# A change to a kernel

A Trainium2 kernel in raw Bass. Each change is traced through the code before it is run; then its result is given, and at the end why.

## The inputs

From the reference program:

~~~python
D_MODEL = 1024
BATCH = 1
SEQ = 256
DEPTH = 2
CHUNK = 64
D_MIX = D_MODEL
POOL_WINDOWS = (2, 4, 8, 16)
N_POOL_GROUPS = len(POOL_WINDOWS)
D_POOL = D_MIX // 4
POOL_GC = D_POOL // N_POOL_GROUPS
D_SGU = D_MIX // 2
SGU_HEADS = 4
SGU_HD = D_SGU // SGU_HEADS
SGU_BLOCK = 128
D_CONV = D_MIX - D_POOL - D_SGU
CONV_W = 3
D_IN = D_POOL + 2 * D_SGU + 3 * D_CONV
SPLITS = (D_POOL, D_POOL + D_SGU, D_POOL + 2 * D_SGU, D_POOL + 2 * D_SGU + D_CONV, D_POOL + 2 * D_SGU + 2 * D_CONV)
D_FF = (7 * D_MODEL) // 2
N_EXPERTS = 8
TOP_K = 2
N_DENSE = (DEPTH + 1) // 2
N_MOE = DEPTH // 2
EPS = 1e-6
Q_BLOCK = 128
D_MIX_2 = D_MODEL
N_HEADS = 8
QK_NOPE = 64
QK_ROPE = 32
QK_DIM = QK_NOPE + QK_ROPE
V_DIM = 64
Q_LORA = 384
KV_LORA = 256
ATTN_W = N_HEADS * V_DIM
CONV_W_2 = D_MIX_2 - ATTN_W
CONV_K = 31
D_FF_2 = 2816
ROPE_THETA = 10000.0
IN_COLS = Q_LORA + KV_LORA + QK_ROPE + 2 * CONV_W_2
_drawn_inputs = setup_inputs
def setup_inputs(seed=0):
    out = dict(first_inputs(seed))
    for name, value in second_inputs(seed + 1).items():
        if name != "x":
            out[name + "_2"] = value
    return out
def setup_inputs(seed=0):
    import zlib
    import numpy as np
    out = dict(_drawn_inputs(seed))
    spreads = {}
    factors = {'sgu_ln_b': 2.846,
     'router_b': 3.614,
     'ffn1_norm_2': 4.349,
     'mix_norm_2': 4.208,
     'q_latent_norm_2': 8.0,
     'kv_latent_norm_2': 8.0,
     'q_norm_2': 8.0,
     'k_norm_2': 8.0,
     'conv_ln_g_2': 4.111,
     'conv_ln_b_2': 4.411,
     'ffn2_norm_2': 5.109}
    for name, (base, spread) in spreads.items():
        noise = np.random.default_rng([zlib.crc32(name.encode()), seed]).standard_normal(out[name].shape)
        drawn = base * np.exp(spread * noise) if base else spread * noise
        out[name] = __import__('jax').numpy.asarray(drawn.astype(out[name].dtype))
    for name, factor in factors.items():
        out[name] = (out[name] * factor).astype(out[name].dtype)
    return out
~~~

## The kernel

This version passes the check below. Parts that the changes do not touch are left out, as marked.

~~~python
from contextlib import ExitStack
import numpy as np
import concourse.bass as bass
from concourse import mybir
F32 = mybir.dt.float32
F32R = mybir.dt.float32r
I32 = mybir.dt.int32
ACT = mybir.ActivationFunctionType
ALU = mybir.AluOpType
AX = mybir.AxisListType.X
P = 128
T = 256
TT = T // P
D = 1024
KD = D // P
F1 = 3584
F2 = 2816
FW = 256
NE = 8
# ... lines 20 to 22 left out
EPS = 1e-6
# ... lines 24 to 26 left out
SH = 4
CW = 3
# ... lines 29 to 34 stand in the diff
SCALE = float(QK) ** -0.5
THETA = 10000.0
# ... lines 37 to 61 left out
def plan():
    stages = []
    at = dict(B=0, S=0, M=0, W=0, F=0)
    def stage(kind, layer, pieces, steps=0, **more):
        stages.append(dict(kind=kind, layer=layer, Q=len(stages), **at, **more))
# ... lines 67 to 91 left out
    for st in plan():
# ... lines 93 to 107 left out
def build(nc, A, rope, hide, out):
    stages = plan()
    with ExitStack() as ctx:
# ... lines 111 to 115 left out
        lo = nc.alloc_sbuf_tensor_at("lo", [P, RING, PIECE], F32R, offset=nc.sbuf_base - 4 * RING * PIECE)
        hi = sb("hi", [P, HRING, PIECE], F32R)
        x = sb("x", [P, TT, D])
# ... lines 119 to 124 stand in the diff
        last_hl = nc.alloc_sbuf_tensor_at("last_hl", [P, 2, T], F32R, offset=nc.sbuf_base - 2 * 4 * 2 * T)
        last_hh = nc.alloc_sbuf_tensor_at("last_hh", [P, 2, T], F32R, offset=nc.sbuf_base - 4 * 2 * T)
# ... lines 127 to 129 left out
        ident = sb("ident", [P, P])
        ones = sb("ones", [P, P])
        before = sb("before", [P, P])
        slots = sb("slots", [P, P])
        zeros = sb("zeros", [P, 512], F32R)
        earlier = sb("earlier", [P, NE, NE])
# ... lines 136 to 138 left out
        rbc = sb("rbc", [P, T])
# ... lines 140 to 142 left out
        gains = sb("gains", [P, D])
# ... lines 144 to 154 left out
        ssq = sb("ssq", [P, 16])
        var = sb("var", [P, 16])
        std = sb("std", [P, 16])
        rstd = sb("rstd", [P, 16])
# ... lines 159 to 171 left out
        sel = sb("sel", [P, TT, NE])
# ... lines 173 to 178 left out
        most = sb("most", [P, 1])
# ... lines 180 to 223 left out
        upad = s3("upad", [P, 4, CPAD + T])
        acc = s3("acc", [P, 4, T])
# ... lines 226 to 243 left out
        banks = ctx.enter_context(nc.psum_tensor("banks", [P, 8, 512], F32))
        bank = [banks[:, i, :] for i in range(8)]
# ... lines 246 to 249 left out
        R_BANK = 5
# ... lines 251 to 271 left out
        main = Ring("")
        again = Ring("spill_")
        x_loaded = [sem(f"x_loaded{t}") for t in range(TT)]
        gain_in = sem("gain_in")
        down_part = sem("down_part")
        x_done = sem("x_done")
        ssq_done = sem("ssq_done")
        var_done = sem("var_done")
# ... lines 280 to 282 left out
        rb_turned = sem("rb_turned")
        rbc_done = sem("rbc_done")
# ... lines 285 to 292 left out
        chain = sem("chain")
# ... lines 294 to 297 left out
        def ev(name):
            if name not in E:
                E[name] = sem(name)
            return E[name]
# ... lines 302 to 316 left out
        def post_before(st):
            p = stages[st["Q"] - 1] if st["Q"] else None
            return p if p and p["kind"] == "post" else None
        wide_gains = [A["norm2_g"][1]] + [gain_of(p) for p in posts]
        def col(name, i, n=1):
            tile, at = where[name]
            return chan[:, tile, at + i:at + i + n]
        def after(st):
            return next((n for n in stages[st["Q"] + 1:] if n["kind"] != "post"), None)
        def weights_of(st):
            l = st["layer"]
            if st["kind"] == "ffn1":
                return A["ffn_w_gate"], A["ffn_w_up"], A["ffn_w_down"]
            w = "ffn1" if st["kind"] == "ffn2a" else "ffn2"
            return A[f"{w}_w_gate_2"][l], A[f"{w}_w_up_2"][l], A[f"{w}_w_down_2"][l]
        HALVES = ((0, 0), (0, 1), (1, 0), (1, 1))
# ... lines 333 to 339 stand in the diff
        Y_BANKS = (4, 0, 1, 5)
        def by_group(s):
# ... lines 342 to 406 left out
        def _(sp):
# ... lines 408 to 439 left out
        def act_hi(act, S, c, i, n=PIECE):
# ... lines 441 to 448 left out
        def act_round_h(act, S, t, turned0=0):
# ... lines 450 to 514 left out
        def act_norm(act, st):
            M, post = st["M"], post_before(st)
# ... lines 517 to 519 left out
            for k in range(KD):
# ... lines 521 to 523 left out
                nc.scalar.activation(xh[:, k, :], bank[TURN[k // 2]][:, k % 2 * T:(k % 2 + 1) * T], ACT.Copy,
                                     scale=col(("gain", M), k)).then_inc(xh_done, 1)
            if not M:
                act_hi(act, main, st["B"] + 1, 0)
            for t in range(TT):
                if M:
                    act.wait_ge(x_done, 4 * M)
                else:
                    act.wait_ge(x_loaded[t], 16)
                nc.scalar.activation(junk[:, t, :], x[:, t, :], ACT.Square,
                                     accum_out=ssq[:, t:t + 1]).then_inc(ssq_done, 1)
            if post:
                for t in range(TT):
                    act.wait_ge(ev("xg_done"), TT * post["layer"] + t + 1)
                    act.wait_ge(ssq_done, TT * M + t + 1)
                    nc.scalar.activation(junk[:, t, :], xn[:, t, :], ACT.Square,
                                         accum_out=ssq[:, 2 + t:3 + t]).then_inc(ev("post_ssq"), 1)
                act.wait_ge(ev("post_var"), post["layer"] + 1)
                nc.scalar.activation(std[:, 2:4], var[:, 2:4], ACT.Sqrt).then_inc(ev("post_std"), 1)
# ... lines 543 to 545 left out
            act.wait_ge(var_done, M + 1)
            nc.scalar.activation(std[:, 0:2], var[:, 0:2], ACT.Sqrt).then_inc(std_done, 1)
        def act_last_norm(act):
            nc.scalar.preload_act_table(ACT.Sqrt)
            for t in range(TT):
                act.wait_ge(x_done, 4 * len(real))
                nc.scalar.activation(junk[:, t, :], x[:, t, :], ACT.Square,
                                     accum_out=ssq[:, t:t + 1]).then_inc(ssq_done, 1)
            act.wait_ge(var_done, len(real) + 1)
            nc.scalar.activation(std[:, 0:2], var[:, 0:2], ACT.Sqrt).then_inc(std_done, 1)
# ... lines 556 to 558 left out
        def act_gathered(act, S, e, halves=(0, 1)):
# ... lines 560 to 601 left out
        def act_mix1(act, st):
# ... lines 603 to 607 left out
            for t in range(TT):
                nc.scalar.activation(gb[:, t, :], bank[3][:, t * 256:t * 256 + 256], ACT.Copy,
                                     scale=rstd[:, t:t + 1]).then_inc(ev("gb_out"), 1)
            act_hi(act, main, B + 6, 0)
            def squares(groups, n):
                act.wait_ge(ev("y_raw"), 2 * l + n)
                for t in range(TT):
                    for g, c0, c1 in groups:
                        nc.scalar.activation(xn[:, t, c0:c1], y1[:, t, c0:c1], ACT.Square,
                                             accum_out=ssq[:, 8 + 3 * t + g:9 + 3 * t + g]).then_inc(ev("y_sq"), 1)
            def turned_y(dst, chunks, n):
                for i, k in enumerate(chunks):
                    act.wait_ge(ev("y_turned"), 4 * l + n + i // 2 + 1)
                    nc.scalar.activation(dst(k), bank[Y_BANKS[k // 2]][:, k % 2 * T:(k % 2 + 1) * T], ACT.Copy,
                                         scale=col(("group", l), k)).then_inc(ev("yh_out"), 1)
            squares(((0, 0, DP), (2, DP + DS, D)), 1)
            act.wait_ge(ev("y_var"), 2 * l + 1)
            nc.scalar.activation(by_group(std)[:, :, ::2], by_group(var)[:, :, ::2], ACT.Sqrt).then_inc(ev("y_std"), 1)
            act_hi(act, main, B + 7, 0)
            act.wait_ge(ev("v_var"), l + 1)
            nc.scalar.activation(std[:, 2:4], var[:, 2:4], ACT.Sqrt).then_inc(ev("v_std"), 1)
            act_hi(act, main, B + 8, 0)
            turned_y(lambda k: yah[:, k if k < 2 else k - 4, :], EDGES, 0)
            for i in range(2):
                act.wait_ge(main.multiplied, B + 7 + i)
                for t in range(TT):
                    nc.scalar.activation(u1[:, t, i * 256:i * 256 + 256], bank[6 + i][:, t * 256:t * 256 + 256],
                                         ACT.Copy, scale=rstd[:, t:t + 1]).then_inc(ev("u_out"), 1)
# ... lines 636 to 638 left out
            nc.scalar.activation(by_group(std)[:, :, 1], by_group(var)[:, :, 1], ACT.Sqrt).then_inc(ev("y_std"), 1)
            turned_y(lambda k: xh[:, k, :], MIDDLE, 2)
            act_hi(act, main, B + 11, 0)
        def act_mix2(act, st):
# ... lines 643 to 646 left out
            for k in range(KD):
                nc.scalar.activation(xT[:, k, :], bank[TURN[k // 2]][:, k % 2 * T:(k % 2 + 1) * T], ACT.Copy,
                                     scale=col(("gain", st["M"]), k)).then_inc(ev("xT_done"), 1)
            def gated(c):
                act.wait_ge(ev("gate_out"), 8 * l + 2 * c + 1)
                nc.scalar.activation(acc[:, c, :], acc[:, c, :], ACT.Sigmoid).then_inc(ev("gate_act"), 1)
                first_tap(c)
            def gated_exp(c):
                act.wait_ge(ev("gate_out"), 8 * l + 2 * c + 1)
                nc.scalar.activation(acc[:, c, :], acc[:, c, :], ACT.Exp, scale=-1.0).then_inc(ev("gate_act"), 1)
            def first_tap(c):
                act.wait_ge(ev("gate_out"), 8 * l + 2 * c + 2)
                nc.scalar.activation(acc[:, c, :], upad[:, c, 0:T], ACT.Identity, scale=col(("cw2", l), c),
                                     bias=col(("cb", l), c)).then_inc(ev("gate_act"), 1)
# ... lines 661 to 690 left out
            for n, (h, t) in enumerate(HALVES):
# ... lines 692 to 698 left out
                if n == 1:
                    act.wait_ge(ev("mix2_var"), 4 * l + 1)
                    nc.scalar.activation(std[:, 2:6], var[:, 2:6], ACT.Sqrt).then_inc(ev("mix2_std"), 1)
# ... lines 702 to 765 left out
            nc.scalar.activation(std[:, 2:4], var[:, 2:4], ACT.Sqrt).then_inc(ev("mix2_std"), 1)
            nc.scalar.preload_act_table(ACT.Silu)
            for b in range(2):
                act.wait_ge(ev("cat_turned"), 4 * l + 3 + b)
                for i in range(2):
                    c = 2 * b + i
                    nc.scalar.activation(acc[:, c, :], bank[b][:, i * T:i * T + T], ACT.Silu,
                                         scale=col(("clg", l), c), bias=col(("clb", l), c)).then_inc(achain, 1)
                act.wait_ge(achain, 4 * l + 2 * b + 2)
                nc.scalar.copy(xh[:, 4 + 2 * b:6 + 2 * b, :], acc[:, 2 * b:2 * b + 2, :]).then_inc(ev("cath_out"), 1)
            act_hi(act, main, B + 13, 0)
        @block.scalar
        def _(act):
# ... lines 779 to 784 left out
            for st in real:
# ... lines 786 to 798 left out
                elif k == "moe":
                    act.wait_ge(rt_done, st["M"] + 1)
                    for t in range(TT):
                        act.wait_ge(ev("moe_xg"), t + 1)
                        nc.scalar.activation(h2h[:, t, :], xn[:, t, :], ACT.Copy,
                                             scale=rstd[:, t:t + 1]).then_inc(ev("h2h_out"), 1)
# ... lines 805 to 825 left out
        def pe_cols(pe, S, c, i, bk, w, free=()):
# ... lines 827 to 838 left out
        def pe_cols_part(pe, c, bk, parts):
            r, hr = c % RING, hslot(main, c)
            for n in parts:
# ... lines 842 to 845 left out
                mm = pe.matmul(o, lo[:, r, a:a + P], xh[:, k, :], start=False, stop=(k == KD - 1),
                               skip_group_check=True)
            return mm
        def pe_cols_first(pe, st, c, bk):
            M, r, hr = st["M"], c % RING, hslot(main, c)
            pe.wait_ge(main.lo_done, split_no(main, c) + 1)
            for k in range(KD):
# ... lines 853 to 855 left out
                for s in range(2):
                    o, a = bank[bk][:, s * T:(s + 1) * T], k * FW + s * P
                    pe.matmul(o, hi[:, hr, a:a + P], xh[:, k, :], start=(k == 0 and s == 0), stop=False,
                              skip_group_check=True)
                    pe.matmul(o, hi[:, hr, a:a + P], xl[:, k, :], start=False, stop=False, skip_group_check=True)
                    mm = pe.matmul(o, lo[:, r, a:a + P], xh[:, k, :], start=False, stop=(k == KD - 1),
                                   skip_group_check=True)
            return mm
        def pe_toks(pe, S, c, bk, cn, ks=range(KD), x0=0, out0=0, stride=256, first=True, last=True, c0=0, row=None,
                    nt=TT):
# ... lines 866 to 875 left out
        def pe_cols2(pe, c, i, b, blocks=(0, 1)):
            r, hr = c % RING, hslot(main, c)
            for s in blocks:
                for k in range(KD):
                    a = k * FW + s * P
                    pe.matmul(bank[b + s][:, :], hi[:, hr, a:a + P], xhl[:, k, :], start=(k == 0), stop=False,
                              skip_group_check=True)
# ... lines 883 to 885 left out
        def pe_turn_x(pe, M, half):
            if M:
                pe.wait_ge(x_done, 4 * (M - 1) + 2 * half + 2)
# ... lines 889 to 894 left out
        def pe_last_rows(pe, st, c, ah, al):
            pe.wait_ge(main.lo_done, split_no(main, c) + 1)
            r, hr = c % RING, hslot(main, c)
            nxt = after(st)
# ... lines 899 to 908 left out
        def pe_turn_r(pe, st):
            n = sum(s["kind"] != "moe" for s in real[:st["M"]])
            pe.wait_ge(rb_done, n + 1)
            for t in range(TT):
                mm = pe.transpose(bank[R_BANK][:, t * P:t * P + P], rb[:, t, :], ident[:, :])
            mm.then_inc(rb_turned, 1)
        def pe_rows(pe, S, c, i, ah, al, nt, first=False, last=False):
            pe.wait_ge(S.lo_done, split_no(S, c) + 1 + 6 * i)
            r, hr = c % RING, hslot(S, c)
            for s in range(2):
                for t in range(nt):
                    tk = slice(t * P, t * P + P)
                    for h in range(2):
                        o = bank[DOWN[2 * t + h]][:, :]
                        wgt = slice(s * D + h * 512, s * D + h * 512 + 512)
                        pe.matmul(o, ah[:, s, tk], hi[:, hr, wgt], start=(first and s == 0), stop=False,
                                  skip_group_check=True)
                        pe.matmul(o, ah[:, s, tk], lo[:, r, wgt], start=False, stop=False, skip_group_check=True)
                    for h in range(2):
                        o = bank[DOWN[2 * t + h]][:, :]
                        wgt = slice(s * D + h * 512, s * D + h * 512 + 512)
                        mm = pe.matmul(o, al[:, s, tk], hi[:, hr, wgt], start=False, stop=(last and s == 1),
                                       skip_group_check=True)
            return mm.then_inc(S.multiplied, 1)
        def open_down(pe, nb):
            for b in range(nb):
                pe.matmul(bank[DOWN[b]][:, :], zeros[:, 0:P], zeros[:, :], start=True, stop=False,
                          skip_group_check=True)
        def pe_wide(pe, S, c, i, bk, free):
            for r in range(2):
# ... lines 939 to 941 left out
                for n in range(4):
                    k, wgt = 4 * r + n, slice(n * WIDE, n * WIDE + WIDE)
                    h, o = hi[:, hslot(S, c + r), wgt], bank[bk][:, :]
                    pe.matmul(o, xh[:, k, 0:P], h, start=(k == 0), stop=False)
# ... lines 946 to 951 stand in the diff
            pe_wide(pe, S, c + 2, i, UP, (S.hf_done, t))
        def pe_turn_h(pe, S, t):
            pe.wait_ge(S.hf_done, t + 1)
            pe.wait_ge(S.hl_done, t)
            for s in range(4):
                mm = pe.transpose(bank[TURNED_H][:, s * P:s * P + P], flat(hf)[:, s * P:s * P + P], ident[:, :])
            mm.then_inc(S.ht_done, 1)
        def pe_wide_rows(pe, S, c, i, first=False, last=False):
# ... lines 960 to 971 left out
        def pe_ffn(pe, st):
# ... lines 973 to 985 left out
            for k in range(KD):
# ... lines 987 to 989 left out
                for s in range(2):
                    a = k * FW + s * P
                    pe.matmul(bank[GATE2 + s][:, :], hi[:, hr, a:a + P], xhl[:, k, :], start=(k == 0), stop=False,
                              skip_group_check=True)
                    mm = pe.matmul(bank[GATE2 + s][:, 0:T], lo[:, r, a:a + P], xhl[:, k, 0:T], start=False,
                                   stop=(k == KD - 1), skip_group_check=True)
# ... lines 996 to 1006 stand in the diff
            pe.wait_ge(main.hl_done, S0 + n)
            pe_last_rows(pe, st, B + 3 * n - 1, last_hh, last_hl)
        def pe_turn(pe, src, banks, chunks, signal):
            for k in chunks:
# ... lines 1011 to 1015 left out
        def pe_gather(pe, S, e, turn=None, first=False):
# ... lines 1017 to 1032 left out
        def pe_experts(pe, S, st):
# ... lines 1034 to 1059 left out
            def expert(e, last):
# ... lines 1061 to 1077 left out
                    begin(B, n * (e + 1), e + 1)
                pe.wait_ge(S.yl_done, 2 * e + 2)
# ... lines 1080 to 1085 stand in the diff
            step1(0)
            with pe.Fori(0, NE - 1) as e:
                expert(e, False)
            expert(NE - 1, True)
        def pe_mix1(pe, st):
            B, l = st["B"], st["layer"]
# ... lines 1092 to 1123 left out
            if l == 0:
                pe.wait_ge(ev("const_pool"), N_POOL)
                pe.wait_ge(ev("const_vec"), N_VEC)
# ... lines 1127 to 1146 left out
        def pe_mix2(pe, st):
# ... lines 1148 to 1165 left out
            pe.wait_ge(ev("gate_out"), 8 * l + 4)
            r = (B + 6) % RING
            for n, (h, t) in enumerate(HALVES):
                if n == 3:
                    pe.wait_ge(ev("gate_out"), 8 * l + 6)
# ... lines 1171 to 1174 left out
                if n == 1:
                    pe.wait_ge(ev("lat_out"), 11 * (l + 1))
                    for g, cs in enumerate(((0, 1, 2), (3, 4))):
                        for u in range(TT):
                            at = T + 2 * (2 * g + u)
                            for c in cs:
                                pe.matmul(bank[R_BANK][:, at:at + 2], latsq[:, c, u * P:u * P + P], ones[:, 0:2],
                                          start=(c == cs[0]), stop=(c == cs[-1]))
                    for u in range(TT):
                        mm = pe.transpose(bank[R_BANK][:, T + 32 + u * ROPE:T + 32 + u * ROPE + ROPE],
                                          peT[0:ROPE, u * P:u * P + P], ident[0:ROPE, 0:ROPE])
                    mm.then_inc(ev("lat_stat"), 1)
# ... lines 1187 to 1194 stand in the diff
                                   raw[:, (B + (7 if k < 2 else 8)) % RING, at:at + 4 * QK], start=(k == 0), stop=(k == 2))
                    if n == 3 and k >= 1:
# ... lines 1197 to 1222 left out
            for i in range(NH + 2):
# ... lines 1224 to 1244 left out
                if i >= 2:
# ... lines 1246 to 1250 left out
                              stop=False)
                    pe.matmul(bank[7][:, h * VD:h * VD + VD], probT[:, h % 2, T:3 * P], v2[:, 1, h, :], start=False,
# ... lines 1253 to 1258 stand in the diff
            for t in range(TT):
                for c in range(4):
                    mm = pe.transpose(bank[6 + t][:, c * P:c * P + P], acc[:, c, t * P:t * P + P], ident[:, :])
            mm.then_inc(ev("c_turned"), 1)
            pe.wait_ge(ev("catl_out"), 4 * l + 2)
            pe.wait_ge(ev("gate_out"), 8 * (l + 1))
# ... lines 1265 to 1271 left out
        def pe_router(pe, M):
            pe.wait_ge(ev("rwl_out"), 1)
            for k in range(KD):
                if k == 2:
                    pe_turn_x(pe, M, 1)
# ... lines 1277 to 1298 stand in the diff
            pe_turn_x(pe, 0, 0)
            pe_turn_x(pe, 0, 1)
            for st in real:
                k = st["kind"]
# ... lines 1303 to 1306 left out
                elif k == "moe":
# ... lines 1308 to 1311 left out
                    with pe.If(flag > 0):
                        pe.wait_ge(main.added, 4 * NE + 1)
                        pe.wait_ge(ev("spill_set"), 1)
                        pe_experts(pe, again, SPILL)
                        pe.wait_ge(again.added, 4 * NE + 1)
# ... lines 1317 to 1322 stand in the diff
        def _(pool):
            g = nc.gpsimd
            n = 0
            def link(ins):
                nonlocal n
                n += 1
                ins.then_inc(pchain, 1)
                pool.wait_ge(pchain, n)
            def load_gain(q):
                pool.dma_start(gains[:, :], wide_gains[q].partition_broadcast(P)).then_inc(gain_in, 16)
# ... lines 1333 to 1367 left out
            for dst, name in ((lng, "sgu_ln_g"), (lnb, "sgu_ln_b"), (psc, "pool_scale")):
                pool.dma_start(dst[:], A[name][1].partition_broadcast(P)).then_inc(ev("small1_in"), 16)
# ... lines 1370 to 1380 stand in the diff
            v = nc.vector
            count = [0]
# ... lines 1383 to 1387 left out
            def link(ins):
                note(ins)
                settle()
            marks = [0]
            def mark(s, inc=1):
                v.memset(touch[:, marks[0]:marks[0] + 1], 0.0).then_inc(s, inc)
                marks[0] += 1
# ... lines 1395 to 1426 left out
            def ffn(st):
                B, n, S0, F0 = st["B"], st["n"], st["S"], st["F"]
                def gate(j):
                    dve.wait_ge(part_done, 2 * F0 + 2 * j + 1)
                    v.tensor_tensor(gsum[:, :, :], both(GATE2), part[:, :, :], ALU.add).then_inc(gsum_made, 1)
# ... lines 1432 to 1436 left out
                def up(j):
                    dve.wait_ge(part_done, 2 * F0 + 2 * j + 2)
                    dve.wait_ge(main.hl_done, S0 + j)
                    v.tensor_tensor(hf[:, :, :], both(UP2), part[:, :, :], ALU.add).then_inc(usum_made, 1)
# ... lines 1441 to 1470 left out
            def turned_rest_x(M, chunks):
                for k in chunks:
                    dve.wait_ge(xh_done, 8 * M + bank_end(k, KD))
                    v.scalar_tensor_tensor(xl[:, k, :], bank[TURN[k // 2]][:, k % 2 * T:(k % 2 + 1) * T],
                                           col(("gain", M), k), xh[:, k, :].bitcast(F32), ALU.mult,
                                           ALU.subtract).then_inc(xl_done, 1)
            def gained(M, t):
                if t == 0:
# ... lines 1479 to 1484 stand in the diff
                    if n == 3:
                        if nxt:
                            turned_rest_x(nxt["M"], range(4))
                        dve.wait_ge(main.multiplied, end)
# ... lines 1489 to 1491 left out
                    v.scalar_tensor_tensor(xs, bank[DOWN[2 * t + h]][:, :], factor, xs, ALU.mult,
                                           ALU.add).then_inc(x_done, 1)
# ... lines 1494 to 1528 stand in the diff
                n = sum(s["kind"] != "moe" for s in real[:M])
# ... lines 1530 to 1541 stand in the diff
                dve.wait_ge(ssq_done, TT * M + TT)
                v.tensor_scalar(var[:, 0:2], ssq[:, 0:2], 1.0 / D, EPS, ALU.mult, ALU.add).then_inc(var_done, 1)
                dve.wait_ge(std_done, M + 1)
                link(v.reciprocal(rstd[:, 0:2], std[:, 0:2]))
                dve.wait_ge(gain_in, 64)
# ... lines 1547 to 1551 left out
            def mix1(st):
# ... lines 1553 to 1632 left out
                v.tensor_scalar(var[:, 2:4], rstd[:, 4:6], EPS, None, ALU.add).then_inc(ev("v_var"), 1)
# ... lines 1634 to 1645 left out
                for t in range(TT):
                    v.tensor_tensor(vn[:, t, :], vn[:, t, :], lnb[:, :], ALU.add).then_inc(ev("vn_out"), 1)
# ... lines 1648 to 1663 left out
            def router(st):
# ... lines 1665 to 1680 left out
                v.tensor_scalar(sel[:], place[:], float(2), None, ALU.is_lt).then_inc(ev("sel_out"), 1)
# ... lines 1682 to 1696 left out
                for t in range(TT):
                    note(v.tensor_scalar(rank[:, t, 1, 0:NE], rank[:, t, 0, 0:NE], -1.0 - P, None, ALU.add))
                settle()
                for t in range(TT):
                    note(v.tensor_scalar(rank[:, t, 0, 0:NE], rank[:, t, 0, 0:NE], -1.0, None, ALU.add))
# ... lines 1702 to 1708 stand in the diff
            def gate_values():
                dve.wait_ge(ev("ex_out"), 1)
                link(v.tensor_tensor(gates[:], ex[:], sel[:], ALU.mult))
                link(v.tensor_reduce(den[:, :], gates[:], AX, ALU.add))
                link(v.reciprocal(rden[:, :], den[:, :]))
# ... lines 1714 to 1725 left out
            def experts(S, st, pass_):
# ... lines 1727 to 1738 left out
                def add(e, b):
                    dve.wait_ge(S.spread, 4 * e + b + 1)
                    xs = x[:, b // 2, b % 2 * 512:b % 2 * 512 + 512]
                    v.scalar_tensor_tensor(xs, bank[(4, 5, 6, 4)[b]][:, :], gates[:, b // 2, bass.ds(e, 1)], xs,
                                           ALU.mult, ALU.add).then_inc(S.added, 1)
# ... lines 1744 to 1773 left out
            def mix2(st):
                B, l = st["B"], st["layer"]
                half = ROPE // 2
# ... lines 1777 to 1786 stand in the diff
                        k = done[c]
                        if k == 1:
                            dve.wait_ge(ev("gate_act"), 8 * l + 2 * c + 2)
                        else:
                            dve.wait_ge(chain, tap_at[c])
                        note(v.scalar_tensor_tensor(acc[:, c, :], upad[:, c, k:k + T], col(("cw2", l), 4 * k + c),
                                                    acc[:, c, :], ALU.mult, ALU.add))
                        done[c], tap_at[c] = k + 1, count[0]
# ... lines 1795 to 1799 left out
                def gate(c):
                    dve.wait_ge(main.multiplied, B + GATED[c] + 1)
                    v.tensor_tensor(acc[:, c, :], bank[GATE_BANKS[c]][:, 0:T], rbc[:, :],
                                    ALU.mult).then_inc(ev("gate_out"), 1)
                def value(c):
                    v.tensor_tensor(upad[:, c, CPAD:], acc[:, c, :], bank[GATE_BANKS[c]][:, T:2 * T],
                                    ALU.mult).then_inc(ev("gate_out"), 1)
# ... lines 1807 to 1825 left out
                conv(9, (0,))
                gated(1)
                conv(9, (0, 1))
# ... lines 1829 to 1835 stand in the diff
                    v.tensor_tensor(qk[:, t, NH + 4 * h:NH + 4 * h + 4, 0:NOPE], bank[KV_BANKS[t][h]][:, :].rearrange(
                        "p (h d) -> p h d", h=4)[:, :, 0:NOPE], qkg[:, l, 1, 0:NOPE].unsqueeze(1).to_broadcast(
                        [P, 4, NOPE]), ALU.mult).then_inc(ev("k_out"), 1)
                for n in range(2):
                    k_out(n)
                    conv(2, ready)
# ... lines 1842 to 1851 left out
                ins.then_inc(ev("small_read"), 1)
                dve.wait_ge(ev("small_read"), l + 1)
# ... lines 1854 to 1875 left out
                v.tensor_scalar(hvar[:, 1], hvar[:, 1], 1.0 / QK, EPS, ALU.mult, ALU.add).then_inc(ev("mix2_var"), 1)
# ... lines 1877 to 1905 left out
                v.tensor_scalar(hvar[:, 0], hvar[:, 0], 1.0 / QK, EPS, ALU.mult, ALU.add).then_inc(ev("mix2_var"), 1)
# ... lines 1907 to 1913 left out
                for h in range(NH):
                    dve.wait_ge(ev("score_out"), 8 * l + h + 1)
                    b = bank[h % 2]
                    note(v.tensor_reduce(nmax[:, 2 * h:2 * h + 1], b[:, 0:P], AX, ALU.max))
                    note(v.tensor_reduce(nmax[:, 2 * h + 1:2 * h + 2], b[:, P:3 * P], AX, ALU.max))
                    settle()
                    v.tensor_tensor(negm[:, 2 * h:2 * h + 2], nmax[:, 2 * h:2 * h + 2], mrq[:, :, h],
                                    ALU.mult).then_inc(ev("neg_max"), 1)
                    if h == 1:
# ... lines 1923 to 1936 stand in the diff
                    ins = v.tensor_tensor(xn[:, t, 0:512].rearrange("p (h d) -> p h d", h=NH),
                                          bank[6 + t][:, :].rearrange("p (h d) -> p h d", h=NH),
# ... lines 1939 to 1953 left out
                v.tensor_scalar(var[:, 2:4], bna[:, :, 1], EPS, None, ALU.add).then_inc(ev("mix2_var"), 1)
# ... lines 1955 to 1967 left out
            def constants():
                v.memset(zeros[:].bitcast(F32), 0.0).then_inc(ev("const_vec"), 1)
# ... lines 1970 to 1982 left out
            def later_constants():
# ... lines 1984 to 1990 left out
                v.memset(wsT[64:P, :, :, 0:64].rearrange("p l h i -> p (l h) i"), 0.0).then_inc(ev("const_vec"), 1)
                dve.wait_ge(ev("const_vec"), N_VEC)
# ... lines 1993 to 1997 left out
            for st in real:
# ... lines 1999 to 2007 left out
                elif k == "moe":
# ... lines 2009 to 2012 left out
                        experts(again, SPILL, 1)
                        dve.nop()
# ... lines 2015 to 2021 stand in the diff
                    join(st, 1.0 if k == "ffn1" else 0.5, st["B"] + 3 * st["n"])
# ... lines 2023 to 2046 left out
def laid_out(inputs):
# ... lines 2048 to 2050 left out
    mix2 = [[by_picks(a["w_in_2"][l], cols) for cols in MIX2_COLS]
            + [by_rows(a["w_ukv_2"][l], 0, 256), by_rows(a["w_uq_2"][l], 0, 256), by_rows(a["w_uq_2"][l], 256, 128)]
            for l in range(2)]
    mix2 = [m[0:3] + m[4:10] + m[3:4] + [by_rows(a["w_out_2"][l], r, FW) for r in range(0, D, FW)]
            for l, m in enumerate(mix2)]
    a["chan"] = np.zeros((P, 4, P), np.float32)
    for tile, at, _, source, layer, n in chan_rows():
# ... lines 2058 to 2088 left out
~~~

## The check

Each version is built for the chip and then run in the instruction-level simulator with its race detector on. The run must end, and the outputs must be finite and agree with the reference within bounds. A version can fail by a data race, a semaphore race, a deadlock, NaN or inf, wrong values, a read of memory that it has not written, or a refusal by the build. The simulator fills memory that was never written with NaN and refuses most reads of bytes that still belong to an earlier tile. The race detector takes semaphore waits and drains, with what follows from them, as order. Queue order serves between TensorE's matmuls and transposes, except in the row-tile case below; on another engine it does not order a compute instruction's write after an earlier compute instruction's read, whatever the distance. It also counts as data races, when nothing orders them, two engines on one PSUM bank and 32-partition quadrant, reads included; two matmuls from different row tiles of one tiling mode into one bank and quadrant; and two Pool instructions in which different Q7 cores both read or both write the same 16 partitions, the cores being counted from each operand's start partition. A wait on an engine's compute instruction covers its earlier compute instructions. Most reads of SBUF or PSUM bytes last written under another tensor's name are refused, padding included.

## Change 1, to the kernel above

~~~diff
--- before.py
+++ after.py
@@ -29,6 +29,7 @@
 NH, QK, NOPE, ROPE, VD = 8, 96, 64, 32, 64
 QL, KVL = 384, 256
 CK = 31
+CK_V = 15
 CPAD = CK - 1
 TOKW = QL + KVL + ROPE
 NEG = -1e30
@@ -119,6 +120,7 @@
         xn = sb("xn", [P, TT, D])
         xhl = sb("xhl", [P, KD, 2 * T], F32R)
         xh, xl = xhl[:, :, 0:T], xhl[:, :, T:2 * T]
+        diag = nc.alloc_sbuf_tensor_at("diag", [P, CK - CK_V, P], F32, offset=nc.sbuf_base)
         part = sb("part", [P, 2, T])
         gsum = sb("gsum", [P, 2, T])
         sg = sb("sg", [P, 2, T])
@@ -333,7 +335,7 @@
         MIX1_BANKS = (1, 7, 2, 3, 0, 1, 6, 7)
         EDGES, MIDDLE = (0, 1, 6, 7), (2, 3, 4, 5)
         KV_BANKS = ((0, 2), (1, 3))
-        Q_BANKS = ((4, 6), (5, 7))
+        Q_BANKS = ((4, 6), (7, 5))
         QT_BANKS = (6, 7, 2, 3)
         GATE_BANKS = (0, 1, 3, 4)
         KEYS = QK + 2
@@ -946,6 +948,9 @@
                     pe.matmul(o, xh[:, k, 0:P], lo[:, (c + r) % RING, wgt], start=False, stop=False)
                     mm = pe.matmul(o, xl[:, k, 0:P], h, start=False, stop=(k == KD - 1))
                 mm.then_inc(S.multiplied, 1)
+        def pe_idle(pe, n):
+            for _ in range(n):
+                pe.matmul(bank[3][:, :], zeros[:, 0:P], zeros[:, :], start=True, stop=True, skip_group_check=True)
         def pe_gate(pe, S, c, i, t):
             pe_wide(pe, S, c, i, GATE, (S.sg_done, t))
         def pe_up(pe, S, c, i, t):
@@ -996,11 +1001,8 @@
             mm.then_inc(main.multiplied, 1)
             pe.wait_ge(main.lo_done, split_no(main, B + 1) + 1)
             pe_cols2(pe, B + 1, 0, UP2, (0,))
-            if not post_before(st):
-                pe_turn_r(pe, st)
+            pe_turn_r(pe, st)
             pe_cols2(pe, B + 1, 0, UP2, (1,)).then_inc(main.multiplied, 1)
-            if post_before(st):
-                pe_turn_r(pe, st)
             pe.wait_ge(rbc_done, sum(s["kind"] != "moe" for s in real[:M]) + 1)
             open_down(pe, 4)
             in_steps(pe, n, step)
@@ -1080,6 +1082,7 @@
                 if last:
                     for b in range(4):
                         spread(e, b)
+                    pe_idle(pe, 2)
                 else:
                     step1(e + 1, before=e)
             begin(B, 0, 0)
@@ -1187,8 +1190,9 @@
             pe_raw_wait(pe, B + 7)
             pe_raw_wait(pe, B + 8)
             pe.wait_ge(ev("lat_out"), 11 * (l + 1))
-            pe.wait_ge(ev("small_read"), l + 1)
             for n, (h, t) in enumerate(HALVES):
+                if n == 3:
+                    pe.wait_ge(ev("small_read"), l + 1)
                 for k in range(3):
                     at = (k * NH * QK if k < 2 else 0) + h * 4 * QK
                     mm = pe.matmul(bank[Q_BANKS[t][h]][:, 0:4 * QK], latT[:, k, t * P:t * P + P],
@@ -1253,6 +1257,15 @@
                               stop=True).then_inc(ev("att_out"), 1)
                 if i == 0:
                     pe_cols_part(pe, B + 9, GATE_BANKS[3], range(12, 16)).then_inc(main.multiplied, 1)
+                if 2 <= i < NH:
+                    if i == 2:
+                        pe.wait_ge(ev("gate_out"), 8 * (l + 1))
+                        pe.wait_ge(ev("diag_made"), (CK - CK_V) * (l + 1))
+                    for k in range(CK_V + (0, 3, 6, 9, 12, 14)[i - 2], CK_V + (3, 6, 9, 12, 14, 16)[i - 2]):
+                        mm = pe.matmul(bank[R_BANK][:, 0:T], diag[:, k - CK_V, :], upad[:, 3, k:k + T],
+                                       start=(k == CK_V), stop=(k == CK - 1))
+                    if i == NH - 1:
+                        mm.then_inc(ev("conv_mm"), 1)
             pe.wait_ge(ev("att_ready"), l + 1)
             pe_turn(pe, xn, (0, 1), range(4), ev("cat_turned"))
             pe.wait_ge(ev("conv31_out"), l + 1)
@@ -1277,22 +1290,27 @@
                 pe.wait_ge(xl_done, 8 * M + k + 1)
                 mm = pe.matmul(bank[0][0:2 * NE, :], rwhl[:, k, :], xhl[:, k, :], start=(k == 0), stop=(k == KD - 1))
             mm.then_inc(ev("logit_out"), 1)
+            pe_idle(pe, 2)
             pe.wait_ge(ev("logT_out"), 1)
             for t in range(TT):
                 for r in range(2):
                     mm = pe.matmul(bank[1][:, t * NE:t * NE + NE], logT[0:2 * NE, r * T + t * P:r * T + t * P + P],
                                    fold[:, :], start=(r == 0), stop=(r == 1))
             mm.then_inc(ev("logit_out"), 1)
+            pe_idle(pe, 8)
             pe.wait_ge(ev("sel_out"), 1)
             pe.matmul(bank[7][:, 0:NE], before[:, :], sel[:, 0, :], start=True, stop=True)
             pe.matmul(bank[7][:, NE:2 * NE], ones[:, :], sel[:, 0, :], start=True, stop=False)
             pe.matmul(bank[7][:, NE:2 * NE], before[:, :], sel[:, 1, :], start=False, stop=True)\
               .then_inc(ev("count_out"), 1)
-            pe.matmul(bank[3][:, 0:NE], ones[:, :], sel[:, 0, :], start=True, stop=False)
-            pe.matmul(bank[3][:, 0:NE], ones[:, :], sel[:, 1, :], start=False, stop=True)\
+            pe.matmul(bank[2][:, 0:NE], ones[:, :], sel[:, 0, :], start=True, stop=False)
+            pe.matmul(bank[2][:, 0:NE], ones[:, :], sel[:, 1, :], start=False, stop=True)\
               .then_inc(ev("total_out"), 1)
+            pe_idle(pe, 6)
         @block.tensor
         def _(pe):
+            pe.wait_ge(ev("const_vec"), 1)
+            pe_idle(pe, 12)
             pe.wait_ge(ev("ident_out"), 1)
             for t in range(TT):
                 pe.wait_ge(x_loaded[t], 16)
@@ -1317,6 +1335,7 @@
                         pe.nop()
                     pe.end_ifs()
                     pe_turn_x(pe, st["M"] + 1, 0)
+                    pe_idle(pe, 7)
                 else:
                     pe_ffn(pe, st)
         @block.gpsimd
@@ -1370,11 +1389,15 @@
             load_gain(0)
             pool.wait_ge(ev("moe_xg"), TT)
             load_gain(1)
-            for g in range(2):
-                pool.wait_ge(ev("xg_done"), TT * (g + 1))
-                load_gain(2 + g)
-                B = next(st["B"] for st in stages if st["kind"] == "mix2" and st["layer"] == g)
-                pool.wait_ge(main.multiplied, B + 9)
+            for l in range(2):
+                pool.wait_ge(ev("xg_done"), TT * (l + 1))
+                load_gain(2 + l)
+                st = next(st for st in stages if st["kind"] == "mix2" and st["layer"] == l)
+                pool.wait_ge(x_done, 4 * st["M"])
+                for k in range(CK_V, CK):
+                    g.tensor_scalar(diag[:, k - CK_V, :], ident[:, :], col(("cw2", l), 4 * k + 3), None,
+                                    ALU.mult).then_inc(ev("diag_made"), 1)
+                pool.wait_ge(main.multiplied, st["B"] + 9)
                 pool.dma_start(qkT[QK:KEYS, :, :], hide).then_inc(ev("mask_in"), 16)
         @block.vector
         def _(dve):
@@ -1479,6 +1502,11 @@
                     dve.wait_ge(gain_in, 16)
                     dve.wait_ge(x_done, 4 * M)
                 v.tensor_tensor(xn[:, t, :], x[:, t, :], gains[:, :], ALU.mult).then_inc(ev("moe_xg"), 1)
+            def post_gained(st, t):
+                if t == 0:
+                    dve.wait_ge(gain_in, 16 * (post_before(st)["layer"] + 2))
+                    dve.wait_ge(x_done, 4 * st["M"])
+                v.tensor_tensor(xn[:, t, :], x[:, t, :], gains[:, :], ALU.mult).then_inc(ev("xg_done"), 1)
             def join(st, factor, end):
                 nxt = after(st)
                 for n, (h, t) in enumerate(((0, 0), (0, 1), (1, 0), (1, 1))):
@@ -1494,35 +1522,31 @@
                 if nxt:
                     if nxt["kind"] == "moe":
                         gained(nxt["M"], 0)
+                    elif post_before(nxt):
+                        post_gained(nxt, 0)
                     turned_rest_x(nxt["M"], range(4, 8))
                     if nxt["kind"] != "moe":
                         lo_piece(main, nxt["B"] + 1, 0)
             def norm(st):
                 M, post = st["M"], post_before(st)
                 if post:
-                    dve.wait_ge(gain_in, 16 * (post["layer"] + 2))
-                    dve.wait_ge(x_done, 4 * M)
-                    for t in range(TT):
-                        v.tensor_tensor(xn[:, t, :], x[:, t, :], gains[:, :], ALU.mult).then_inc(ev("xg_done"), 1)
+                    post_gained(st, 1)
                 if st["kind"] == "moe":
                     gained(M, 1)
                 dve.wait_ge(ssq_done, TT * M + TT)
                 if post:
                     v.tensor_scalar(var[:, 2:4], ssq[:, 0:2], 1.0 / D, EPS, ALU.mult, ALU.add).then_inc(ev("post_var"), 1)
+                    dve.wait_ge(ev("post_var"), post["layer"] + 1)
+                    link(v.tensor_scalar(rstd[:, 4:6], var[:, 2:4], EPS, None, ALU.mult))
+                    dve.wait_ge(ev("post_ssq"), TT * (post["layer"] + 1))
+                    v.scalar_tensor_tensor(var[:, 0:2], ssq[:, 2:4], 1.0 / D, rstd[:, 4:6], ALU.mult,
+                                           ALU.add).then_inc(var_done, 1)
                     dve.wait_ge(ev("post_std"), post["layer"] + 1)
                     link(v.reciprocal(rstd[:, 2:4], std[:, 2:4]))
-                    link(v.tensor_tensor(rstd[:, 4:6], rstd[:, 2:4], rstd[:, 2:4], ALU.mult))
-                    dve.wait_ge(ev("post_ssq"), TT * (post["layer"] + 1))
-                    link(v.tensor_tensor(rstd[:, 4:6], rstd[:, 4:6], ssq[:, 2:4], ALU.mult))
-                    v.tensor_scalar(var[:, 0:2], rstd[:, 4:6], 1.0 / D, EPS, ALU.mult, ALU.add).then_inc(var_done, 1)
                 else:
                     v.tensor_scalar(var[:, 0:2], ssq[:, 0:2], 1.0 / D, EPS, ALU.mult, ALU.add).then_inc(var_done, 1)
                 dve.wait_ge(std_done, M + 1)
-                if post:
-                    link(v.reciprocal(rstd[:, 4:6], std[:, 0:2]))
-                    link(v.tensor_tensor(rstd[:, 0:2], rstd[:, 4:6], rstd[:, 2:4], ALU.mult))
-                else:
-                    link(v.reciprocal(rstd[:, 0:2], std[:, 0:2]))
+                link(v.reciprocal(rstd[:, 0:2], std[:, 0:2]))
                 mark(rt_done)
                 if st["kind"] == "moe":
                     return
@@ -1530,12 +1554,12 @@
                 for t in range(TT):
                     ins = v.tensor_scalar(rb[:, t, :], ones[:, :], rstd[:, t:t + 1], None, ALU.mult)
                 ins.then_inc(rb_done, 1)
+                dve.wait_ge(rb_turned, n + 1)
+                v.tensor_copy(rbc[:, :], bank[R_BANK][:, 0:T]).then_inc(rbc_done, 1)
                 if post:
                     for t in range(TT):
                         note(v.tensor_scalar(x[:, t, :], xn[:, t, :], rstd[:, 2 + t:3 + t], None, ALU.mult))
                     settle()
-                dve.wait_ge(rb_turned, n + 1)
-                v.tensor_copy(rbc[:, :], bank[R_BANK][:, 0:T]).then_inc(rbc_done, 1)
                 dve.wait_ge(rbc_done, n + 1)
             def last_norm():
                 M = len(real)
@@ -1702,7 +1726,7 @@
                 settle()
                 pick_of(main, 0, 0)
                 dve.wait_ge(ev("total_out"), 1)
-                link(v.tensor_reduce(most[:, :], bank[3][:, 0:NE], AX, ALU.max))
+                link(v.tensor_reduce(most[:, :], bank[2][:, 0:NE], AX, ALU.max))
                 v.tensor_scalar(spill[0:1, 0:1], most[0:1, 0:1], float(P), None, ALU.is_gt).then_inc(ev("spill_known"), 1)
                 low(1)
                 lo_piece(main, st["B"] + 1, 0)
@@ -1777,10 +1801,10 @@
                 note(v.memset(upad[:, :, 0:CPAD], 0.0))
                 note(v.tensor_tensor(qkg[:, l, 1, 0:NOPE], qkg[:, l, 1, 0:NOPE], qkg[:, l, 0, 0:NOPE], ALU.mult))
                 note(v.tensor_tensor(r2t[:, :], rstd[:, 0:2], rstd[:, 0:2], ALU.mult))
-                done, tap_at, ready = [1] * 4, [0] * 4, [0, 1, 2]
+                done, tap_at, ready, end = [1] * 4, [0] * 4, [0, 1, 2], (CK, CK, CK, CK_V)
                 def conv(n, chunks):
                     for _ in range(n):
-                        left = [c for c in chunks if done[c] < CK]
+                        left = [c for c in chunks if done[c] < end[c]]
                         if not left:
                             return
                         c = min(left, key=lambda c: tap_at[c])
@@ -1829,7 +1853,7 @@
                 gated(2)
                 conv(24, ready)
                 lo_piece(main, B + 9, 0)
-                conv(20, ready)
+                conv(16, ready)
                 def k_out(n):
                     h, t = HALVES[n]
                     dve.wait_ge(ev("head_sq"), 8 * l + n + 1)
@@ -1923,14 +1947,15 @@
                         gated_exp(3)
                     if h == 2:
                         ready.append(3)
-                    conv((3, 3, 2, 8, 2, 8, 8, 8)[h], ready)
+                    conv((4, 2, 2, 6, 3, 6, 6, 6)[h], ready)
                     if h in (2, 4):
                         lo_piece(main, B + 9 + h // 2, 0)
                     if h == 0:
                         gate(3)
                 conv(200, ready)
+                dve.wait_ge(ev("conv_mm"), l + 1)
                 settle()
-                mark(ev("conv31_out"))
+                v.tensor_tensor(acc[:, 3, :], acc[:, 3, :], bank[R_BANK][:, 0:T], ALU.add).then_inc(ev("conv31_out"), 1)
                 dve.wait_ge(ev("att_out"), 8 * (l + 1))
                 link(v.reciprocal(rsum[:].rearrange("p t h -> p (t h)"), psum_p[:, :]))
                 for t in range(TT):
@@ -2015,7 +2040,9 @@
                     dve.end_ifs()
                     mark(x_done, 4)
                     lo_piece(main, after(st)["B"], 0)
-                    turned_rest_x(st["M"] + 1, range(KD))
+                    turned_rest_x(st["M"] + 1, range(4))
+                    post_gained(after(st), 0)
+                    turned_rest_x(st["M"] + 1, range(4, KD))
                     lo_piece(main, after(st)["B"] + 1, 0)
                 else:
                     ffn(st)
~~~

### Trace

1. Hunks in diff order:
 - `CK_V = 15`.
 - `diag` [P,16,P] F32 at `offset=nc.sbuf_base`.
 - `Q_BANKS` t=1 becomes (7, 5).
 - `pe_idle` writes bank 3.
 - `pe_turn_r` goes between the two `pe_cols2` calls in every case.
 - `pe_idle` calls in experts, router, prologue and after moe.
 - `small_read` wait moves to n == 3.
 - Sixteen conv taps of chunk 3 go to TensorE in bank 5, with new `conv_mm` and `diag_made`.
 - Router total moves from bank 3 to bank 2.
 - Pool builds `diag`.
 - `post_gained` is split: t=0 in `join` or after moe, t=1 in `norm`.
 - Post-norm algebra changes, and the `rbc` copy precedes the x rewrite.
 - DVE stops chunk 3 at tap 15 and adds bank 5 before `conv31_out`.

2. Placement of `diag`: 16*128*4 = 8192 bytes, starting where `part` starts. `part`, `gsum` and `sg` take 2048 each, so the last 2048 bytes fall on what follows `sg` (declaration left out). No net SBUF growth. `last_hl` and `last_hh` alias `gsum` and `sg`, so they are covered too. Does Pool overwrite live FFN data? Pool first waits `x_done, 4 * st["M"]`, meaning the four joins of the FFN before mix2. The last join add waits `main.multiplied` at `B + 3n`, so `pe_last_rows` has read `last_hh` and `last_hl`, and the DVE and ACT producers lie before that. Ordered.

3. After use: the next FFN writes `part` first from matmul results that TensorE issues after the conv matmuls, and DVE has waited `conv_mm`. Names are rewritten before they are read. At l = 1 Pool waits a later `x_done`, past the l = 0 matmuls. `diag_made` needs 16 at l = 0 and 32 at l = 1, with 16 increments per layer. Each Pool instruction starts at partition 0 in every operand, so cores keep their own partitions.

4. Operands: GpSimd reads `ident` and `chan`, both SBUF, and writes SBUF; PSUM is untouched. `ident` was used by TensorE and `chan` by ACT before that `x_done`, so their values are ordered through the chain. The load lines of `chan` are left out.

5. Taps: for i = 2..7 the ranges are 15-17, 18-20, 21-23, 24-26, 27-28, 29-30. `start` falls at k = 15 and `stop` at k = 30. DVE has taps 1..14 and ACT `first_tap` has tap 0 with bias, so 31 taps occur once each. Column `4 * k + 3` matches DVE's `4 * k + c`. A diagonal stationary operand gives weight times row. The last slice is 30:286, the exact end of `upad`.

6. Can TensorE wait for ever at i == 2? It wants `gate_out` 8(l+1), eight increments from four gates and four values. DVE's gating of chunk 3 is at h == 1, needing score 2, issued at i = 1, and ACT's `gated_exp(3)`. Before the change DVE already stalled there ahead of `neg_max` for head 2, so ACT must reach it before head 2's softmax. The work of heads 0 and 1 is issued by TensorE before this new wait, as it stands after the attention matmul in the body. No cycle in the printed lines; ACT's loop itself is left out.

7. Bank 5: does the conv start while the Q result (h=1, t=1) is still read there? The `gate_out` increment comes from DVE after the Q variance `hvar[:, 0]`, which follows the head squares, so the reads precede it. Within the loop scores use banks 0 and 1 and attention banks 6 and 7; other lines are left out. The final add waits `conv_mm`, then signals `conv31_out`, which TensorE waits before `c_turned` and anything later in bank 5. `settle()` precedes the add, so acc's earlier taps have landed.

8. Q order: n = 0,1,2,3 now uses banks 4, 7, 6, 5. The small statistics live in bank 5 (`R_BANK`, columns T and up), and only n = 3 writes it, after `small_read`. Banks 4, 7 and 6 still follow `lat_out, 11 * (l + 1)`. Transposes into banks 6 and 7 now need n = 2 and n = 1, both earlier than the old n = 3, so an existing wait is not weakened.

9. Post norm: old rstd was v^-1/2 * (s/v + EPS)^-1/2 = (s + EPS*v)^-1/2. New `var[:, 0:2]` is s/D + EPS*v, with v in `var[:, 2:4]`. Same value. DVE waits its own `post_var` before rereading v, and links `rstd[:, 4:6]`. ACT issues the `post_std` and `std_done` roots in the order DVE's signals arrive, with `var_done` raised before the `post_std` wait, so no circle.

10. `post_gained`: post 0 wants `gain_in` 32, load 1, issued after `moe_xg` 2; post 1 wants 48, load 2, issued after `xg_done` 2. Counts TT*(l+1) are met by one increment in join or moe and one in norm. The new position follows `x_done` of all four adds, and xn's earlier readers (`h2h`, the attention turn) precede those adds. The x rewrite stays after the squares and after xn. `pe_turn_r` now precedes the second `pe_cols2` in the post case too; `rb` depends on nothing from that second half, so no wait closes on itself.

11. `pe_idle` in bank 3: `zeros` is the first `const_vec` increment, waited by `const_vec, 1`. In the router the calls follow `xl_done` 8M+8, so every turn bank has been read. The total's move to bank 2 clears bank 3 of DVE's `most` read. The call at the end of the last expert follows `yl_done`, and `add` reads only banks 4, 5, 6.

12. Two open spots. `pe_idle(pe, 7)` follows `pe_turn_x(..., 0)`, whose two banks ACT and DVE read; if bank 3 were among `TURN[0:2]` it would collide. Also, DVE issues `pick_of(main, 0, 0)` before `most` reads bank 2, so an early gather into bank 2 would race. The definitions of `TURN` and the gather's banks are left out, so neither is shown to fail.

13. Weighing: semaphore counts, tap ranges, algebra and the aliasing all close on printed lines. The riskiest new access is Pool's write of `diag` over the FFN buffers, closed by `pool.wait_ge(x_done, 4 * st["M"])`; the residual risk is a bank conflict at banks 2 or 3. A pass is the forecast, with a data race as the alternative.

Verdict before the run: it passes the check (chance of passing: 71 in 100).

### Result

The version passed the check. It also gave the right result on a Trainium2 chip.

## Why change 1 passed

A near version failed with a data race:

~~~text
PsumBankConflict: PSUM bank conflict (core 0): DVE READ(banks) and the earlier PE WRITE(banks) both use PSUM bank 3, partitions 0-31, and nothing orders them: the earlier instruction is PE instruction #2375 and engine DVE is only synchronized with PE instructions through #2369.
Prior Instruction I-5004 :  PE Matmult out=[dt.float32@banks_set+1536:[[4096, 128], [1, 512]]] in=[dt.float32r@zeros_set:[[512, 128], [1, 512]], dt.float32r@zeros_set:[[512, 128], [1, 128]]] start_tensor_calc=True stop_tensor_calc=True tile_size=(128, 128) tile_position=(0, 0) 
[cut]
~~~

From that version to this one (the hunks that bear on the fault; 6 others are left out):

~~~diff
--- before.py
+++ after.py
@@ -1304,6 +1304,6 @@
             pe.matmul(bank[7][:, NE:2 * NE], before[:, :], sel[:, 1, :], start=False, stop=True)\
               .then_inc(ev("count_out"), 1)
-            pe.matmul(bank[3][:, 0:NE], ones[:, :], sel[:, 0, :], start=True, stop=False)
-            pe.matmul(bank[3][:, 0:NE], ones[:, :], sel[:, 1, :], start=False, stop=True)\
+            pe.matmul(bank[2][:, 0:NE], ones[:, :], sel[:, 0, :], start=True, stop=False)
+            pe.matmul(bank[2][:, 0:NE], ones[:, :], sel[:, 1, :], start=False, stop=True)\
               .then_inc(ev("total_out"), 1)
             pe_idle(pe, 6)
@@ -1726,5 +1727,5 @@
                 pick_of(main, 0, 0)
                 dve.wait_ge(ev("total_out"), 1)
-                link(v.tensor_reduce(most[:, :], bank[3][:, 0:NE], AX, ALU.max))
+                link(v.tensor_reduce(most[:, :], bank[2][:, 0:NE], AX, ALU.max))
                 v.tensor_scalar(spill[0:1, 0:1], most[0:1, 0:1], float(P), None, ALU.is_gt).then_inc(ev("spill_known"), 1)
                 low(1)
~~~

The place nearest to breaking was the router's count total. The added `pe_idle(pe, 6)` stands directly after the matmul that increments `total_out`. Each idle matmul writes all of `bank[3]`, and nothing makes TensorE hold those writes until DVE has read the total.

In the near version the total was also in bank 3. A wait on `total_out` covers the signalling matmul and TensorE instructions before it, not later ones. The message fits: DVE is synchronized only through #2369, and the conflicting write is #2375, a matmul with both operands from `zeros`. Six idle matmuls after #2369 end at #2375, so the read is very likely the `most` reduction.

This version writes `bank[2][:, 0:NE]` and reduces `bank[2][:, 0:NE]`, so the idle writes and that read share no bank. The six other hunks are not printed; the diff's heading marks them as not bearing on the fault.

The deciding rule comes from the message and the Trainium skill's PSUM page: a TensorE write and a VectorE read of one bank and quadrant need an order. On a chip the old pair could collide, or an idle matmul, whose operands are both from `zeros`, could overwrite the total before the read; not run. The original kernel also used bank 3, but issued no idle matmul after the total.

The trace in hindsight. The trace reached the outcome for the right reason. Step 11 decided it: "The total's move to bank 2 clears bank 3 of DVE's `most` read." It did not spell out that the six later idle matmuls escape the `total_out` wait. Step 13 ranked the `diag` write as riskiest, but kept banks 2 and 3 as the residual risk. One sentence of step 6 says too much: the loop runs `NH + 2` times with attention only under `if i >= 2`, so when the new wait at `i == 2` is reached only one head's attention matmuls have been issued, not those of heads 0 and 1. Its conclusion does not need those attention matmuls, so it stands.

Steps 2, 4, 6, 7 and 12 rest in part on left-out lines: what follows `sg`, the `chan` load, ACT's attention loop, other users of bank 5, and `TURN` with the gather's banks. The checker's pass settles both doubts of step 12 for the simulator: neither `pe_idle(pe, 7)` after the turns nor the early `pick_of` conflicts. The right result was also seen on the chip.

To carry over. When filler matmuls are added after a TensorE instruction that signals a reader, check that their PSUM bank differs from the one the reader still needs, because the reader's wait does not cover matmuls issued after the signal.
